# A change to a kernel

A Trainium2 kernel in raw Bass. Each change is traced through the code before it is run; then its result is given, and at the end why.

## The inputs

From the reference program:

~~~python
D_MODEL = 1024
BATCH = 1
SEQ = 512
DEPTH = 1
N_ATTN_HEADS = 8
HEAD_DIM = 64
ATTN_WIDTH = N_ATTN_HEADS * HEAD_DIM
POOL_WIDTH = D_MODEL - ATTN_WIDTH
POOL_WINDOWS = (2, 4, 8, 16)
N_POOL_GROUPS = len(POOL_WINDOWS)
POOL_GROUP = POOL_WIDTH // N_POOL_GROUPS
IN_WIDTH = 3 * ATTN_WIDTH + POOL_WIDTH
MOBA_BLOCK = 256
MOBA_TOPK = 3
QUERY_CHUNK = 32
D_FF = 4 * D_MODEL
EPS = 1e-6
N_MEM = 256
R_HEAD = 64
R_HEADS = D_MODEL // R_HEAD
R_WIDTH = R_HEADS * R_HEAD
R_LORA_W = 64
R_LORA_A = 64
R_LORA_G = 160
LNX_EPS = 64e-5
N_HEADS = 16
N_KV = 4
N_HG = N_HEADS // N_KV
CMP_BLOCK = 32
CMP_STRIDE = 16
CMP_HIDDEN = 256
SEL_BLOCK = 64
SEL_TOPK = 16
WINDOW = 512
Q_BLOCK = 32
FORCE_SCORE = 1e4
REL_BUCKETS = 32
REL_MAX_DIST = 128
CA_HEADS = 4
CA_HEAD_DIM = D_MODEL // CA_HEADS
D_FF_2 = 2816
CONV_W = 3
NORM_EPS = 1e-6
QK_EPS = 1e-6
RWKV_COLS = 3 * R_WIDTH + R_LORA_W + R_LORA_A + R_LORA_G
NSA_KV = N_KV * HEAD_DIM
GATE_COLS = 2 * D_MODEL
_drawn_inputs = setup_inputs
def setup_inputs(seed=0):
    out = dict(first_inputs(seed))
    for name, value in second_inputs(seed + 1).items():
        if name != "x":
            out[name + "_2"] = value
    return out
def setup_inputs(seed=0):
    import zlib
    import numpy as np
    out = dict(_drawn_inputs(seed))
    spreads = {}
    factors = {'norm_mix': 3.377,
     'pool_scale': 4.211,
     'norm_mlp': 2.721,
     'rel_bias_2': 195.312,
     'norm_mix_2': 4.297,
     'rwkv_w2_2': 4.836,
     'rwkv_a0_2': 4.141,
     'rwkv_kk_2': 44.296,
     'rwkv_ka_2': 5.61,
     'rwkv_lnx_w_2': 64.0,
     'rwkv_lnx_b_2': 64.0,
     'nsa_q_gain_2': 26.073,
     'nsa_k_gain_2': 26.021,
     'cmp_pe_k_2': 8.0,
     'cmp_pe_v_2': 26.664,
     'norm_cross_2': 8.0,
     'norm_mem_2': 8.0,
     'ca_q_gain_2': 8.0,
     'ca_k_gain_2': 8.0,
     'norm_ffn_2': 28.702,
     'ffn_conv_b_2': 38.498}
    for name, (base, spread) in spreads.items():
        noise = np.random.default_rng([zlib.crc32(name.encode()), seed]).standard_normal(out[name].shape)
        drawn = base * np.exp(spread * noise) if base else spread * noise
        out[name] = __import__('jax').numpy.asarray(drawn.astype(out[name].dtype))
    for name, factor in factors.items():
        out[name] = (out[name] * factor).astype(out[name].dtype)
    return out
~~~

## The kernel

This version passes the check below. Parts that the changes do not touch are left out, as marked.

~~~python
from contextlib import ExitStack
import concourse.bass as bass
import numpy as np
from concourse import mybir
F32 = mybir.dt.float32
F32R = mybir.dt.float32r
ACT = mybir.ActivationFunctionType
ALU = mybir.AluOpType
AX = mybir.AxisListType
P = 128
S = 512
D = 1024
DT_ = D // P
NT = S // P
HD = 64
H1 = 8
D_FF = 4096
N_MEM = 256
RH = 16
CH = 64
NCH = S // CH
NKV = 4
# ... lines 23 to 31 left out
RING = 4
SPLIT = 2
NA, NX = 3, 5
UNIT = 1024
# ... lines 36 to 69 left out
    at = 0
# ... lines 71 to 81 left out
VECS = {}
def vec_columns():
    at = 0
# ... lines 85 to 95 left out
        self.units = []
# ... lines 97 to 106 left out
    def take_acc(self, n=1):
        a = self.n_acc
        self.n_acc += n
        return a
    def take_aux(self, n=1):
        a = self.n_aux
        self.n_aux += n
        return a
    def take_unit(self, acc, n=UNIT):
        self.units.append((len(self.units), n, acc, None))
        return len(self.units) - 1
    def take_split(self, acc, n=UNIT, last=True):
# ... lines 119 to 123 left out
        g, _, last, used = self.split[m]
        self.split[m] = (g, acc, last, used)
        self.units[g] = (g, self.units[g][1], acc, m)
# ... lines 127 to 132 left out
        self.acc_full = sem("acc_full")
        self.acc_drained = [sem(f"acc_drained{b}") for b in range(NA)]
        self.aux_full = sem("aux_full")
        self.aux_drained = [sem(f"aux_drained{b}") for b in range(NX)]
# ... lines 137 to 167 left out
    def acc(self, t):
        return self.ps[:, t % NA, :]
    def aux(self, t):
        return self.ps[:, NA + t % NX, :]
    def wait_acc_full(self, eng, t):
        eng.wait_ge(self.acc_full, t + 1)
    def wait_acc_drained(self, eng, t):
        eng.wait_ge(self.acc_drained[t % NA], t // NA + 1)
    def open_acc(self, pe, t):
        if t >= NA:
            self.wait_acc_drained(pe, t - NA)
    def wait_aux_full(self, eng, t):
        eng.wait_ge(self.aux_full, t + 1)
    def wait_aux_drained(self, eng, t):
        eng.wait_ge(self.aux_drained[t % NX], t // NX + 1)
    def open_aux(self, pe, t):
        if t >= NX:
            self.wait_aux_drained(pe, t - NX)
    def weights(self, pe, g):
        pe.wait_ge(self.w_loaded[g % RING], 16 * (g // RING + 1))
        return self.wring[:, g % RING, :]
    def wait_split_used(self, eng, m):
        _, acc, last, used = self.split[m]
# ... lines 191 to 207 left out
    def split_product(self, pe, out, units, src, wait=False, m=P):
        at = 0
# ... lines 210 to 228 left out
    def const(self, name, lo=0, hi=P):
        at, n = CONST[name]
# ... lines 231 to 234 left out
    def __init__(self, k):
        self.k = k
        k.stages.append(self)
# ... lines 238 to 243 left out
    def scalar(self, act):
        pass
# ... lines 246 to 248 left out
    def __init__(self, k, t, n, eps, floor=False):
        self.k, self.t, self.n, self.eps, self.floor = k, t, n, eps, floor
        self.at = k.reserve("root", 1)
# ... lines 252 to 271 left out
    def __init__(self, k, src, dst, gain, wait_src, n=S, source=None, apart=False):
# ... lines 273 to 276 left out
        self.src, self.dst, self.gain, self.wait_src, self.n = src, dst, gain, wait_src, n
# ... lines 278 to 282 left out
    def wait_dst(self, pe, j):
        pe.wait_ge(self.k.xn_ready, self.ready0 + j + 1)
# ... lines 285 to 294 left out
    def scalar(self, act):
        for j in range(DT_ - 1 if self.gradual else 0, DT_):
            self.tile_scalar(act, j)
        if not self.apart:
            self.root.guess(act)
# ... lines 300 to 333 left out
    def __init__(self, k, name, x, gain, hi, lo, wait_src, source=None, power=1, squared=None):
        super().__init__(k)
        self.x, self.gain, self.hi, self.lo, self.wait_src, self.gradual = x, gain, hi, lo, wait_src, source is not None
# ... lines 337 to 340 left out
        self.hi_ready = k.sem(f"{name}_hi_ready")
# ... lines 342 to 390 left out
    def take(self, dve):
        k = self.k
        k.wait_aux_full(dve, self.t)
        dve.tensor_scalar(k.root_in[:, :], k.aux(self.t), EPS, None, ALU.add).then_inc(k.aux_drained[self.t % NX], 1)
# ... lines 395 to 409 left out
    def __init__(self, k, src, dst, gain, root, beside):
        super().__init__(k)
        self.src, self.dst, self.gain, self.root = src, dst, gain, root
        beside.norm = self
        self.ready0 = k.reserve("xn", DT_)
    def wait_dst(self, eng, j):
        eng.wait_ge(self.k.xn_ready, self.ready0 + j + 1)
# ... lines 417 to 426 left out
        self.x, self.gain, self.both, self.hi, self.lo, self.wait_src = x, gain, both, hi, lo, wait_src
# ... lines 428 to 430 left out
        self.hi_ready = k.sem(f"{name}_hi_ready")
# ... lines 432 to 455 left out
    def scalar(self, act):
        self.tile_scalar(act, DT_ - 1)
        self.k.act_tables(act, LN_EXP)
# ... lines 459 to 499 left out
        host.beside = self
        self.src, self.dst, self.gain, self.wait_src, self.n = src, dst, gain, wait_src, n
# ... lines 502 to 506 left out
    def wait_dst(self, eng, j):
        eng.wait_ge(self.k.xn_ready, self.ready0 + j + 1)
# ... lines 509 to 554 left out
    def __init__(self, k, outs, src, wait_src, drains, groups=(8,), kind="features", m=P, n=S):
        super().__init__(k)
        self.src, self.wait_src, self.drains, self.groups, self.kind, self.m, self.n = (
            src, wait_src, drains, groups, kind, m, n)
        self.outs, self.begin = outs, None
        self.ts, self.us = [], []
        for _ in range(outs):
# ... lines 562 to 567 left out
        for i, (t, units) in enumerate(zip(self.ts, self.us)):
# ... lines 569 to 599 left out
    def scalar(self, act):
        self.run(act, "scalar")
# ... lines 602 to 604 left out
    def __init__(self, k, name, src, hi, lo, wait_src, alone=False, lo_free=None):
        super().__init__(k)
        self.alone, self.lo_free = alone, lo_free
        self.src, self.hi, self.lo, self.wait_src = src, hi, lo, wait_src
        self.tiles = src.shape[1]
        self.hi_ready = k.sem(f"{name}_hi_ready")
# ... lines 611 to 615 left out
    def scalar(self, act):
        for j in range(self.tiles):
            self.wait_src(act, j)
            act.activation(self.hi[:, j, :], self.src[:, j, :], ACT.Copy).then_inc(self.hi_ready, 1)
# ... lines 620 to 634 left out
class SplitStage(Stage):
    def __init__(self, k, after):
        super().__init__(k)
        self.ts, self.us = [], []
        self.begun, self.then = after is not None, None
        if after is not None:
            after.then = self
    def take(self, n=UNIT, groups=1):
        t = self.k.take_acc()
        self.ts.append(t)
        sizes = [n] if groups == 1 else [kc * P for kc in groups]
        self.us.append([self.k.take_split(t, size, last=(i == len(sizes) - 1)) for i, size in enumerate(sizes)])
        return t
    def tensor(self, pe):
        pass
    def convert_first(self, eng, convert):
        if not self.begun:
            for u in self.us[0]:
                convert(eng, u)
    def convert_next(self, eng, convert, i):
# ... lines 655 to 666 stand in the diff
    def scalar(self, act):
        if self.host is None:
            self.convert(act)
class Ahead(Stage):
    def __init__(self, k):
        super().__init__(k)
        self.us = [k.take_split(None) for _ in range(SPLIT)]
    def scalar(self, act):
        for u in self.us:
            self.k.convert_hi(act, u)
# ... lines 677 to 679 left out
class SplitProject(SplitStage):
    def __init__(self, k, outs, src, drains, groups=1, wait=True, after=None, deferred=False):
        super().__init__(k, after)
        self.src, self.drains, self.wait, self.norm, self.deferred = src, drains, wait, None, deferred
        self.beside = None
        for _ in range(outs):
            self.take(groups=groups)
# ... lines 687 to 730 left out
    def scalar(self, act):
        self.run(act, "scalar", self.k.convert_hi)
def copy_out(k, dst, scale=1.0, m=P, n=S):
    def scalar(act, t):
        k.wait_acc_full(act, t)
        act.activation(dst, k.acc(t)[0:m, 0:n], ACT.Copy, scale=scale).then_inc(k.acc_drained[t % NA], 1)
    return {"scalar": scalar}
def copy_tokens(k, dst, m, blocks=NT):
    def scalar(act, t):
        k.wait_acc_full(act, t)
        src = k.acc(t)[:, 0:blocks * m].rearrange("p (b m) -> p b m", m=m)
        act.activation(dst, src, ACT.Copy).then_inc(k.acc_drained[t % NA], 1)
    return {"scalar": scalar}
def scale_out(k, dst, gain):
    def scalar(act, t):
        k.wait_acc_full(act, t)
        act.activation(dst, k.acc(t), ACT.Copy, scale=gain).then_inc(k.acc_drained[t % NA], 1)
    return {"scalar": scalar}
def add_residual(k, x):
    def vector(dve, t):
        k.wait_acc_full(dve, t)
        dve.tensor_tensor(x, x, k.acc(t), ALU.add).then_inc(k.acc_drained[t % NA], 1)
    return {"vector": vector}
# ... lines 754 to 758 left out
def add_scaled(k, x, root, tmp, dst=None):
# ... lines 760 to 765 left out
class Hidden:
    def __init__(self, k, hi, lo, tmp):
        self.k, self.hi, self.lo, self.tmp = k, hi, lo, tmp
        self.relu_ready = k.sem("mlp_relu_ready")
        self.hi_ready = k.sem("mlp_hi_ready")
        self.squared = k.sem("mlp_squared")
        self.lo_ready = k.sem("mlp_lo_ready")
    def drain(self, n):
        k = self.k
        relu, square = self.tmp[:, n % 2, :], self.tmp[:, 2 + n % 2, :]
        hi, lo = self.hi[n // 8 % 2][:, n % 8, :], self.lo[n // 8 % 2][:, n % 8, :]
# ... lines 777 to 793 left out
    def __init__(self, hidden, g):
        self.hidden, self.first = hidden, 8 * g
        self.hi, self.lo = hidden.hi[g % 2], hidden.lo[g % 2]
        self.drains = [hidden.drain(8 * g + i) for i in range(8)]
# ... lines 798 to 801 left out
class Load(Stage):
    def __init__(self, k, x, consts, vecs, weights):
        super().__init__(k)
        self.x, self.consts, self.vecs, self.w = x, consts, vecs, weights
    def sync(self, sp):
        k = self.k
        sp.dma_start(k.vecs[:, :], self.vecs).then_inc(k.vec_loaded, 16)
        for g, n, _, _ in k.units:
# ... lines 810 to 814 left out
            if g >= RING:
                _, _, acc, split = k.units[g - RING]
# ... lines 817 to 823 left out
class Pool(Stage):
    def __init__(self, k, u, sums, mixed, cat, u_ts):
        super().__init__(k)
        self.u, self.sums, self.mixed, self.cat, self.u_ts = u, sums, mixed, cat, u_ts
        self.ts = [k.take_acc() for _ in range(4)]
        self.g = k.take_unit(self.ts[-1], 4 * P)
        self.mixed_ready = k.sem("pool_mixed_ready")
    def gpsimd(self, pool):
# ... lines 832 to 834 left out
        for g in range(4):
# ... lines 836 to 843 left out
            mean = s[:, (g + 1) % 2, :]
# ... lines 845 to 868 left out
    def __init__(self, q, keys, values, table, gate=None, compressed=None, first=True, last=True, ready=()):
        self.q, self.keys, self.values, self.table, self.gate, self.compressed = q, keys, values, table, gate, compressed
        self.first, self.last, self.ready = first, last, ready
# ... lines 872 to 875 left out
class Attention(Stage):
    def __init__(self, k, name, units, dst, buf):
        super().__init__(k)
        self.units, self.dst, self.b = units, dst, buf
# ... lines 880 to 1008 left out
        b, at = self.b, slice(2 * i, 2 * i + 2)
# ... lines 1010 to 1046 left out
    def exps(self, act, u, i):
# ... lines 1048 to 1061 left out
    def scalar(self, act):
        n = len(self.units)
        copy = lambda dst, src: act.activation(dst, src, ACT.Copy)
# ... lines 1065 to 1097 left out
class CompressedSoftmax(Stage):
    def __init__(self, k, q, keys, table, gates, mx, wait_q, waits, wait_table):
        super().__init__(k)
        self.q, self.keys, self.table, self.gates, self.mx, self.wait_q, self.waits = (
            q, keys, table, gates, mx, wait_q, waits)
        self.wait_table = wait_table
        self.ts = [k.take_acc() for _ in range(4)]
# ... lines 1105 to 1128 left out
    def vector(self, dve):
        k, n = self.k, HQ * NT
        self.wait_table(dve)
        for b, t in enumerate(self.ts):
            k.wait_acc_full(dve, t)
            x = self.table[:, 8 * (b // 2) + b % 2:8 * (b // 2) + 8:2, :]
            dve.tensor_tensor(x, x, k.acc(t)[:, 0:4 * NT * NCMP].rearrange("p (h n) -> p h n", h=4), ALU.add).then_inc(k.acc_drained[t % NA], 1)
# ... lines 1136 to 1151 left out
    def scalar(self, act):
        act.wait_ge(self.shifted, 1)
        x = row(self.table)
        act.activation(x, x, ACT.Exp).then_inc(self.p_ready, 1)
class ProjectNorm(Stage):
    def __init__(self, k, outs, src, wait_src, raw, dst, gain, mean, span=1, n=S, eps=EPS, beside=None):
        super().__init__(k)
# ... lines 1159 to 1164 stand in the diff
                self.ts.append(t)
                self.us.append(k.take_unit(t))
            if i == 0 and beside is not None:
                beside.move_mean()
# ... lines 1169 to 1173 left out
    def wait_dst(self, eng, i):
        eng.wait_ge(self.k.xn_ready, self.ready0 + i + 1)
    def tensor(self, pe):
        k = self.k
        for i in range(self.outs + 1):
            if i < self.outs:
# ... lines 1180 to 1186 left out
                mm.then_inc(k.acc_full, 1)
            if i == 0 and self.beside is not None:
                self.beside.mean(pe)
            if i >= 1 and i % self.span == 0:
# ... lines 1191 to 1197 left out
                mm.then_inc(k.acc_full, 1)
    def scalar(self, act):
        k = self.k
        k.act_tables(act, LN_EXP)
# ... lines 1202 to 1207 stand in the diff
                    act.wait_ge(k.square_used, self.beside.used0 + DT_ - 1)
                if i >= 4:
                    k.wait_acc_full(act, self.mt[(i - 4) // self.span])
                act.activation(k.square[:, i % 4, 0:self.n], k.acc(t)[:, 0:self.n], ACT.Square).then_inc(
                    k.square_ready, 1)
                act.wait_ge(k.square_ready, self.sq0 + i + 1)
                act.nop().then_inc(k.acc_drained[t % NA], 1)
            if i == 0 and self.beside is not None:
# ... lines 1216 to 1224 stand in the diff
                dve.scalar_tensor_tensor(self.dst(i), self.raw(i), self.gain(i), r, ALU.mult, ALU.mult).then_inc(
                    k.xn_ready, 1)
class BiasTables(Stage):
# ... lines 1228 to 1232 left out
        self.ts = [k.take_acc() for _ in range(2)]
# ... lines 1234 to 1238 left out
    def tensor(self, pe):
        k, o = self.k, self.operands
        pe.wait_ge(o.ready, 2)
        for half, t in enumerate(self.ts):
# ... lines 1243 to 1245 left out
            pe.matmul(k.acc(t)[0:HQ, :], o.rows[:, HQ:2 * HQ], hot, start=False, stop=True).then_inc(k.acc_full, 1)
    def scalar(self, act):
        k = self.k
        for half, t in enumerate(self.ts):
            k.wait_acc_full(act, t)
            act.activation(self.line[:, half * S:(half + 1) * S], k.acc(t)[0:HQ, :], ACT.Copy).then_inc(
                k.acc_drained[t % NA], 1)
    def gpsimd(self, pool):
# ... lines 1254 to 1267 left out
        for i, n in enumerate(self.SHOWN):
            c0 = S - P * (i + 1) + 31
            pool.tensor_copy(self.comp[:, :, i * NCMP:i * NCMP + n], self.wide[:, :, c0:c0 + 16 * (n - 1) + 1:16]).then_inc(
                self.comp_ready, 1)
# ... lines 1272 to 1281 stand in the diff
                self.us.append([ahead.us[i]])
                k.bind_split(ahead.us[i], self.ts[i])
            elif i < outs:
# ... lines 1285 to 1290 stand in the diff
        self.sq0 = k.reserve("square", outs)
        self.ready0 = k.reserve("xn", outs)
    def wait_dst(self, eng, i):
        eng.wait_ge(self.k.xn_ready, self.ready0 + i + 1)
    def tensor(self, pe):
        k = self.k
        for i in range(self.outs + 1):
# ... lines 1298 to 1303 stand in the diff
                for r in range(self.span):
                    j = i - self.span + r
                    pe.wait_ge(k.square_ready, self.sq0 + j + 1)
                    mm = pe.matmul(k.acc(t), k.const(self.mean), k.square[:, j % 4, :], start=(r == 0),
                                   stop=(r == self.span - 1))
# ... lines 1309 to 1323 stand in the diff
                if i >= 4:
                    k.wait_acc_full(act, self.mt[(i - 4) // self.span])
# ... lines 1326 to 1345 stand in the diff
                        k.xn_ready, 1)
            if self.beside is not None:
                self.beside.vector_step(dve, i)
class TableRows(Stage):
    def __init__(self, k, rel, rel_last, bucket, tab, hot_in, hot, rows, wait_free):
# ... lines 1351 to 1357 left out
        self.hi_ready = k.sem("bias_rows_hi_ready")
# ... lines 1359 to 1374 left out
    def scalar(self, act):
        act.wait_ge(self.tab_ready, 2)
        act.activation(self.rows[:, 0:HQ], self.tab[:, 2, :], ACT.Copy).then_inc(self.hi_ready, 1)
        act.wait_ge(self.hot_loaded, 16)
        act.activation(self.hot, self.hot_in, ACT.Copy).then_inc(self.ready, 1)
class Compress(Stage):
    def __init__(self, k, src, swapped, raw_ready, staged, raw, tmp, hid, keys_raw, key_norm, keys, values):
        super().__init__(k)
        self.src, self.swapped, self.raw_ready, self.staged = src, swapped, raw_ready, staged
        self.raw, self.tmp, self.hid = raw, tmp, hid
        self.keys_raw, self.key_norm, self.keys, self.values = keys_raw, key_norm, keys, values
# ... lines 1386 to 1392 left out
        for _ in range(2):
            self.ht.append(k.take_acc())
            self.hu.append([k.take_unit(self.ht[-1]) for _ in range(4)])
        self.tt = [k.take_aux() for _ in range(2)]
# ... lines 1397 to 1406 left out
    def vector(self, dve):
        k = self.k
        for b in range(2):
            self.raw_ready(dve, b)
            first = VECS[("pe_k", "pe_v")[b]]
# ... lines 1412 to 1529 left out
    def __init__(self, k, src, dst, waits):
        super().__init__(k)
        self.src, self.dst, self.waits = src, dst, waits
        self.done = k.sem("keys_spread")
# ... lines 1534 to 1544 left out
    def __init__(self, k, g, wait):
        super().__init__(k)
        self.g, self.wait = g, wait
# ... lines 1548 to 1551 left out
    def __init__(self, k, y, xn, merged, tanh, first, wait_merged=None, after=None):
        super().__init__(k, after)
        self.y, self.xn, self.merged, self.tanh, self.first, self.wait_merged = y, xn, merged, tanh, first, wait_merged
        for _ in range(2 * DT_):
# ... lines 1556 to 1592 left out
    def __init__(self, k, xn, rkv, zwa, zg, aa, bb, end, lora, tmp, stream, normed, after=None):
        super().__init__(k, after)
        self.xn, self.rkv, self.zwa, self.zg, self.aa, self.bb, self.end = xn, rkv, zwa, zg, aa, bb, end
        self.lora, self.tmp, self.stream, self.normed = lora, tmp, stream, normed
# ... lines 1597 to 1603 left out
        self.at = {i: n for n, i in enumerate(self.order)}
        self.st = k.take_aux()
# ... lines 1606 to 1648 left out
    def wait_scaled(self, eng, q=7):
        eng.wait_ge(self.aa_done, q + 1)
        eng.wait_ge(self.rest_done, q + 1)
    def wait_keys(self, eng, q):
        eng.wait_ge(self.aa_done, q + 1)
        eng.wait_ge(self.bb_done, q + 1)
# ... lines 1655 to 1767 left out
        dst, t, z = self.dst(i), self.ts[n], k.square[0:m, 2 + n % 2, :]
# ... lines 1769 to 1792 left out
        _, kx, _ = self.rkv
# ... lines 1794 to 1853 left out
        rr, kx, _ = self.rkv
# ... lines 1855 to 1868 left out
class RwkvScan(Stage):
# ... lines 1870 to 1877 left out
        self.prep, self.buf, self.ra = prep, buf, ra
# ... lines 1879 to 1994 left out
        def copy(t, dst):
            k.wait_aux_full(act, t)
            act.activation(dst, k.aux(t).rearrange("p (a b) -> p a b", b=CH), ACT.Copy).then_inc(
                k.aux_drained[t % NX], 1)
# ... lines 1999 to 2109 left out
    def weigh(self, dve, c):
        k, b = self.k, self.buf
        r, kx, _ = (self.chunk(x, c) for x in self.prep.rkv)
# ... lines 2113 to 2122 left out
class RwkvOutput(Stage):
# ... lines 2124 to 2134 left out
        self.us = [k.take_unit(self.gt[-1]), k.take_unit(self.gt[-1])]
# ... lines 2136 to 2171 left out
    def vector(self, dve):
        k = self.k
        for p in range(9):
            if p < 8:
                y, t = self.y[:, p, :], self.mt[p]
                k.wait_acc_full(dve, t)
                dve.tensor_tensor(y, y, k.acc(t), ALU.subtract).then_inc(k.acc_drained[t % NA], 1)
            if p:
# ... lines 2180 to 2182 left out
                dve.nop().then_inc(self.var_ready, 1)
                dve.nop().then_inc(k.acc_drained[t % NA], 1)
        for half in range(2):
# ... lines 2186 to 2191 left out
            for p in range(4 * half, 4 * half + 4):
                y = self.y[:, p, :]
                k.after_dve(dve, dve.scalar_tensor_tensor(y, y, k.vec("lnx_w", p), self.root[:, p, :], ALU.mult, ALU.mult))
                k.after_dve(dve, dve.scalar_tensor_tensor(y, y, k.vec("lnx_b", p), self.bonus[:, p, :], ALU.add, ALU.add))
                t = self.gt[p]
                k.wait_acc_full(dve, t)
# ... lines 2198 to 2248 stand in the diff
                mm.then_inc(k.acc_full, 1)
            if h + 2 < 4:
                self.scores(pe, h + 2)
# ... lines 2252 to 2260 stand in the diff
        k, b = self.k, self.buf
        dve.wait_ge(self.p_ready, 4 * (h + 1))
        inv = b.inv[:, h % 2, :]
        k.after_dve(dve, dve.reciprocal(inv, b.sum[:, h % 2, :]))
        for i in range(NT):
# ... lines 2266 to 2306 stand in the diff
    def __init__(self, k, xs, hi, lo, abuf, t0, t1, out, after=None):
        super().__init__(k, after)
        self.xs, self.hi, self.lo, self.abuf, self.t0, self.t1, self.out = xs, hi, lo, abuf, t0, t1, out
        for _ in range(2 * FT2):
            self.take()
        self.at, self.bt = self.ts[0::2], self.ts[1::2]
        self.conv_ready = k.sem("conv_ready")
        self.tanh_ready = k.sem("silu_tanh_ready")
        self.hi_ready = k.sem("ffn_hi_ready")
        self.lo_ready = k.sem("ffn_lo_ready")
    def wait_hi(self, eng, j):
        eng.wait_ge(self.hi_ready, j + 1)
    def wait_lo(self, eng, j):
        eng.wait_ge(self.lo_ready, j + 1)
    def tensor(self, pe):
        k = self.k
        for i, t in enumerate(self.ts):
            k.open_acc(pe, t)
            k.split_product(pe, k.acc(t), self.us[i], self.xs, wait=(i == 0))
# ... lines 2326 to 2380 left out
    def __init__(self, k, name, dst, src, waits):
        super().__init__(k)
        self.dst, self.src, self.waits = dst, src, waits
        self.done = k.sem(name)
# ... lines 2385 to 2390 left out
class Alibi(Stage):
    def __init__(self, k, table):
        super().__init__(k)
        self.table = table
        self.ready = k.sem("alibi_ready")
    def scalar(self, act):
        k = self.k
        act.wait_ge(k.const_loaded, 16)
        for h in range(H1):
            act.activation(self.table[:, h, :], k.const("neg_dist"), ACT.Copy,
                           scale=float(2.0 ** (-8.0 * (h + 1) / H1))).then_inc(self.ready, 1)
class Store(Stage):
    def __init__(self, k, out, wait_x):
        super().__init__(k)
        self.out, self.wait_x = out, wait_x
        self.stored = k.sem("out_stored")
# ... lines 2407 to 2412 left out
    def __init__(self, view, slots, ct, small):
        slots = [view(at, [TRI_N]) for at in slots]
        self.p, self.pt = (slots[0:2], slots[2:4]), slots[4:6]
        self.ct = view(ct, [S], parts=64)
        self.negmax, self.sum, self.inv = (view(small + 16 * i, [2, 2 * NT]) for i in range(3))
class CrossBuffers:
    def __init__(self, view, at):
        self.p = view(at, [2, NT * N_MEM])
        self.pt = view(at + 2048, [2 * S])
        self.max, self.negmax, self.sum, self.inv = (view(at + 3072 + 8 * i, [2, NT]) for i in range(4))
def build(nc, x, consts, vecs, weights, bucket, rel, rel_last, mem, lora_in, out):
    with ExitStack() as ctx:
# ... lines 2425 to 2428 left out
        k.w_hi = ctx.enter_context(nc.sbuf_tensor("w_hi", [P, SPLIT, UNIT], F32R))
        k.w_lo = ctx.enter_context(nc.sbuf_tensor("w_lo", [P, SPLIT, UNIT], F32R))
# ... lines 2431 to 2445 left out
        def view_r(name, at, shape):
# ... lines 2447 to 2466 left out
        def tiles(ap):
            return lambda j: ap[:, j, :]
# ... lines 2469 to 2479 left out
        xn32 = view(31840, [DT_, S])
# ... lines 2481 to 2487 left out
        pu = SplitProject(k, 4, n1, [scaled_out(k, u1[:, i, 16:16 + S], 1.0, k.root[:, :]) for i in range(4)], wait=False,
                          after=pq)
# ... lines 2490 to 2595 left out
        keys, values = view(37848, [124]), view(37972, [NKV, HD], parts=64)
# ... lines 2597 to 2600 left out
        ahead = Ahead(k)
        def gate_tanh():
            def scalar(act, t):
                k.wait_acc_full(act, t)
                act.activation(gate, k.acc(t)[:, 0:NT * 48].rearrange("p (b m) -> p b m", m=48), ACT.Tanh,
                               scale=0.5).then_inc(k.acc_drained[t % NA], 1)
# ... lines 2607 to 2623 left out
        for pair in range(DT_):
# ... lines 2625 to 2630 left out
            for b in range(2):
                at = 6 * pair + 1 + b
                pairs.append(HeadPair(q2[:, pair, :], kd[b][:, g, :],
# ... lines 2634 to 2636 left out
                                      first=(b == 0), last=(b == 1), ready=ready if b == 0 else ()))
# ... lines 2638 to 2640 left out
        mem_t = view(32768, [DT_, N_MEM])
        load_mem = Move(k, "mem_loaded", mem_t, mem, [lambda e: at2.wait_out(e, DT_ - 1)])
        xs7 = SplitTiles(k, "gate2_input", xn, view_r("gate2_input_hi", 8192, [DT_, S]),
                         view_r("gate2_input_lo", 12288, [DT_, S]), lambda e, j: at2.wait_out(e, DT_ - 1))
        ys2 = SplitTiles(k, "nsa_y", q2, view_r("nsa_y_hi", 24576, [DT_, S]), view_r("nsa_y_lo", 28672, [DT_, S]),
                         lambda e, j: at2.wait_out(e, DT_ - 1))
        bn = Gated(k, ys2, xs7, merged, tanh, first=False,
                   wait_merged=lambda e: [k.wait_acc_drained(e, t) for t in br.bt], after=begin_gated2)
        ms = SplitTiles(k, "merged", merged, view_r("merged_hi", 16384, [DT_, S]), view_r("merged_lo", 4096, [DT_, S]),
                        lambda e, c: e.wait_ge(k.merged_ready, c + 1))
        def add_half(i):
            def vector(dve, t):
# ... lines 2653 to 2655 left out
                dve.scalar_tensor_tensor(k.x[:, i, :], k.acc(t), 0.5, k.x[:, i, :], ALU.mult, ALU.add).then_inc(
                    k.acc_drained[t % NA], 1)
            return {"vector": vector}
        pm = SplitProject(k, 8, ms, [add_half(i) for i in range(8)], after=bn)
        nm = NormBeside(k, pm, mem_t, mem_t, "norm_mem", lambda e, j: load_mem.wait_done(e), N_MEM)
        xn32 = view(8192, [DT_, S])
        nx = Norm(k, k.x, xn32, "norm_cross", drained(pm), source=pm, apart=True)
        q3, k3 = view(12288, [DT_, S]), view(16384, [DT_, N_MEM])
# ... lines 2664 to 2684 stand in the diff
                     view(36868, [2, S]), view(35844, [2, S]), k.square[:, 0:2], after=pco)
        pf = SplitProject(k, 8, ff, [add_scaled(k, k.x[:, i, :], k.root[:, :], (k.root_y, k.root_in)[i % 2][:, :]) for i in range(8)],
                          groups=(8, 8, 6), after=ff)
        Store(k, out, drained(pf))
        def scaled_gain(dve):
            dve.tensor_scalar(gain8[:, :], k.vec("q_gain"), 0.125, None, ALU.mult).then_inc(gain_ready, 1)
            first, second = (k.vecs[:, VECS[n]:VECS[n] + DT_] for n in ("norm_final", "norm_mix_2"))
            dve.tensor_tensor(both_gains, first, second, ALU.mult).then_inc(gain_ready, 1)
# ... lines 2693 to 2696 left out
        def _(sp):
# ... lines 2698 to 2700 left out
        def _(pe):
# ... lines 2702 to 2704 left out
        def _(dve):
# ... lines 2706 to 2710 left out
        def _(act):
# ... lines 2712 to 2714 left out
        def _(pool_engine):
# ... lines 2716 to 2718 left out
def tiled(w, m=P):
    kt = w.shape[0] // P
    return [w[:, i:i + m].reshape(kt, P, -1).transpose(1, 0, 2).reshape(P, -1) for i in range(0, w.shape[1], m)]
# ... lines 2722 to 2727 left out
def stream(a):
# ... lines 2729 to 2759 left out
    units += queries[SPLIT:SPLIT + 1] + [np.concatenate([ck, cv], axis=1)] + queries[SPLIT + 1:]
    units += tiled(part["ks"]) + tiled(part["kw"]) + tiled(part["vs"]) + tiled(part["vw"])
    for gw, bw in zip(tiled(part["m1"]), tiled(a["w_branch_nsa_2"][0])):
# ... lines 2763 to 2769 stand in the diff
    for t in tiled(a["ffn_down_2"][0]):
        units += cut_units(t, (8, 8, 6))
    return units
# ... lines 2773 to 2814 left out
~~~

## The check

Each version is built for the chip and then run in the instruction-level simulator with its race detector on. The run must end, and the outputs must be finite and agree with the reference within bounds. A version can fail by a data race, a semaphore race, a deadlock, NaN or inf, wrong values, a read of memory that it has not written, or a refusal by the build. The simulator fills memory that was never written with NaN and refuses most reads of bytes that still belong to an earlier tile. The race detector takes semaphore waits and drains, with what follows from them, as order. Queue order serves between TensorE's matmuls and transposes, except in the row-tile case below; on another engine it does not order a compute instruction's write after an earlier compute instruction's read, whatever the distance. It also counts as data races, when nothing orders them, two engines on one PSUM bank and 32-partition quadrant, reads included; two matmuls from different row tiles of one tiling mode into one bank and quadrant; and two Pool instructions in which different Q7 cores both read or both write the same 16 partitions, the cores being counted from each operand's start partition. A wait on an engine's compute instruction covers its earlier compute instructions. Most reads of SBUF or PSUM bytes last written under another tensor's name are refused, padding included.

## Change 1, to the kernel above

~~~diff
--- before.py
+++ after.py
@@ -655,12 +655,15 @@
         for u in self.us[i + 1] if i + 1 < len(self.us) else self.then.us[0] if self.then else []:
             convert(eng, u)
 class Begin(SplitStage):
-    def __init__(self, k, host=None):
+    def __init__(self, k, host=None, inside=False):
         super().__init__(k, None)
-        self.host = host
+        self.host, self.inside = host, inside
         if host is not None:
             host.begin = self
     def vector(self, dve):
+        if not self.inside:
+            self.convert_rest(dve)
+    def convert_rest(self, dve):
         self.convert_next(dve, self.k.convert_lo, -1)
     def convert(self, act):
         self.convert_next(act, self.k.convert_hi, -1)
@@ -1159,6 +1162,7 @@
         self.outs, self.src, self.wait_src, self.raw, self.dst, self.gain, self.mean, self.span, self.n = (
             outs, src, wait_src, raw, dst, gain, mean, span, n)
         self.ts, self.us, self.mt, self.roots, self.beside = [], [], [], [], beside
+        self.begin = self.hosted = None
         for i in range(outs + 1):
             if i < outs:
                 t = k.take_acc()
@@ -1202,6 +1206,8 @@
         for i in range(self.outs + 1):
             if i < self.outs:
                 t = self.ts[i]
+                if self.begin is not None and i == self.outs - 1:
+                    self.begin.convert(act)
                 k.wait_acc_full(act, t)
                 act.activation(self.raw(i), k.acc(t)[:, 0:self.n], ACT.Copy)
                 if i == 0 and self.beside is not None:
@@ -1216,9 +1222,13 @@
                 self.beside.root.guess(act)
             if i >= 1 and i % self.span == 0:
                 self.roots[i // self.span - 1].guess(act)
+            if self.hosted is not None:
+                self.hosted.scalar_step(act, i)
     def vector(self, dve):
         k = self.k
         for a, root in enumerate(self.roots):
+            if self.begin is not None and a == len(self.roots) - 1:
+                self.begin.convert_rest(dve)
             root.take_mean(dve)
             r = root.refine(dve)
             for i in range(a * self.span, (a + 1) * self.span):
@@ -1272,10 +1282,11 @@
     def wait_ready(self, eng):
         eng.wait_ge(self.comp_ready, NT)
 class SplitProjectNorm(SplitStage):
-    def __init__(self, k, outs, src, raw, dst, gain, mean, span=1, after=None, ahead=None, beside=None):
+    def __init__(self, k, outs, src, raw, dst, gain, mean, span=1, after=None, ahead=None, beside=None, filler=None):
         super().__init__(k, after)
         self.outs, self.src, self.raw, self.dst, self.gain, self.mean, self.span = outs, src, raw, dst, gain, mean, span
         self.mt, self.roots, self.ahead, self.beside = [], [], len(ahead.us) if ahead else 0, beside
+        self.filler = filler
         for i in range(outs + 1):
             if i < self.ahead:
                 self.ts.append(k.take_acc())
@@ -1285,6 +1296,8 @@
                 self.take()
             if i == self.ahead and beside is not None:
                 beside.take_last_weights()
+            if i == outs and filler is not None:
+                filler.take()
             if i >= 1 and i % span == 0:
                 self.mt.append(k.take_acc())
                 self.roots.append(InverseRoot(k, self.mt[-1], S, EPS))
@@ -1298,6 +1311,8 @@
             if i < self.outs:
                 k.open_acc(pe, self.ts[i])
                 k.split_product(pe, k.acc(self.ts[i]), self.us[i], self.src, wait=(i == 0))
+            elif self.filler is not None:
+                self.filler.product(pe, 0)
             if i >= 1 and i % self.span == 0:
                 t = self.mt[i // self.span - 1]
                 k.open_acc(pe, t)
@@ -1309,15 +1324,16 @@
                 mm.then_inc(k.acc_full, 1)
             if self.beside is not None:
                 self.beside.tensor_step(pe, i)
+    def convert_second(self, eng, convert):
+        if not self.ahead:
+            self.convert_first(eng, convert)
+            self.convert_next(eng, convert, 0)
     def scalar(self, act):
         k = self.k
-        if not self.ahead:
-            self.convert_first(act, k.convert_hi)
+        self.convert_second(act, k.convert_hi)
         k.act_tables(act, LN_EXP)
         for i in range(self.outs + 1):
             if i < self.outs:
-                if i + 1 >= self.ahead:
-                    self.convert_next(act, k.convert_hi, i)
                 t = self.ts[i]
                 k.wait_acc_full(act, t)
                 act.activation(self.raw(i), k.acc(t), ACT.Copy)
@@ -1326,20 +1342,25 @@
                 act.activation(k.square[:, i % 4, :], k.acc(t), ACT.Square).then_inc(k.square_ready, 1)
                 act.wait_ge(k.square_ready, self.sq0 + i + 1)
                 act.nop().then_inc(k.acc_drained[t % NA], 1)
+            elif self.filler is not None:
+                self.filler.copy(act, 0)
+            if i + 2 <= self.outs:
+                self.convert_next(act, k.convert_hi, i + 1)
             if i >= 1 and i % self.span == 0:
                 self.roots[i // self.span - 1].guess(act)
             if self.beside is not None:
                 self.beside.scalar_step(act, i)
     def vector(self, dve):
         k = self.k
-        if not self.ahead:
-            self.convert_first(dve, k.convert_lo)
+        self.convert_second(dve, k.convert_lo)
         for i in range(self.outs + 1):
-            if i < self.outs and i + 1 >= self.ahead:
-                self.convert_next(dve, k.convert_lo, i)
-            if i >= 1 and i % self.span == 0:
+            normed = i >= 1 and i % self.span == 0
+            if normed:
                 root = self.roots[i // self.span - 1]
                 root.take_mean(dve)
+            if i + 2 <= self.outs:
+                self.convert_next(dve, k.convert_lo, i + 1)
+            if normed:
                 r = root.refine(dve)
                 for j in range(i - self.span, i):
                     dve.scalar_tensor_tensor(self.dst(j), self.raw(j), self.gain(j), r, ALU.mult, ALU.mult).then_inc(
@@ -2198,51 +2219,95 @@
                 dve.tensor_tensor(y, y, k.acc(t), ALU.mult).then_inc(k.acc_drained[t % NA], 1)
     def wait_out(self, eng, c):
         self.k.wait_acc_drained(eng, self.gt[c])
+class HostedTiles(SplitTiles):
+    def __init__(self, k, host, name, src, hi, lo, wait_src, first=2):
+        super().__init__(k, name, src, hi, lo, wait_src, alone=True)
+        host.hosted, self.first = self, first
+    def scalar(self, act):
+        pass
+    def scalar_step(self, act, i):
+        at = 2 * (i - self.first)
+        for j in range(at, at + 2) if 0 <= at < self.tiles else ():
+            self.wait_src(act, j)
+            act.activation(self.hi[:, j, :], self.src[:, j, :], ACT.Copy).then_inc(self.hi_ready, 1)
+class MemoryValues:
+    def __init__(self, k, src, dst):
+        self.k, self.src, self.dst = k, src, dst
+        self.ts, self.us = [], []
+    def take(self):
+        self.ts.append(self.k.take_acc())
+        self.us.append(self.k.take_unit(self.ts[-1]))
+    def product(self, pe, i):
+        k, t = self.k, self.ts[i]
+        k.open_acc(pe, t)
+        w = k.weights(pe, self.us[i]).rearrange("p (c m) -> p c m", m=P)
+        for b in range(N_MEM // P):
+            for c in range(DT_):
+                mm = pe.matmul(k.acc(t)[:, b * P:(b + 1) * P], self.src[:, c, b * P:(b + 1) * P], w[:, c, :],
+                               start=(c == 0), stop=(c == DT_ - 1))
+        mm.then_inc(k.acc_full, 1)
+    def copy(self, act, i):
+        k, t = self.k, self.ts[i]
+        k.wait_acc_full(act, t)
+        act.activation(self.dst[:, :, i * P:(i + 1) * P], k.acc(t)[:, 0:N_MEM].rearrange("p (b m) -> p b m", m=P),
+                       ACT.Copy).then_inc(k.acc_drained[t % NA], 1)
+    def wait(self, eng, i):
+        self.k.wait_acc_drained(eng, self.ts[i])
 class CrossAttention(Stage):
-    def __init__(self, k, q, keys, values, out, buf, waits):
+    BEHIND_TURNS = ((2,), (3,), (4, 5), (6, 7))
+    def __init__(self, k, q, keys, values, tiles, out, buf, wait_q, wait_keys):
         super().__init__(k)
-        self.q, self.keys, self.values, self.out, self.buf, self.waits = q, keys, values, out, buf, waits
+        self.q, self.keys, self.values, self.tiles, self.out, self.buf, self.wait_q, self.wait_keys = (
+            q, keys, values, tiles, out, buf, wait_q, wait_keys)
+        self.begin = None
         self.st, self.tt, self.ot = [], [], []
-        for h in range(2):
-            self.st.append([k.take_acc(), k.take_acc()])
+        self.st.append([k.take_aux(), k.take_aux()])
+        tiles.take()
+        self.st.append([k.take_aux(), k.take_aux()])
         for h in range(4):
-            self.tt.append([k.take_acc(), k.take_acc()])
+            self.tt.append([k.take_aux(), k.take_aux()])
+            for _ in self.BEHIND_TURNS[h]:
+                tiles.take()
             self.ot.append([k.take_acc(), k.take_acc()])
             if h + 2 < 4:
-                self.st.append([k.take_acc(), k.take_acc()])
+                self.st.append([k.take_aux(), k.take_aux()])
         self.max_ready = k.sem("cross_max_ready")
         self.p_ready = k.sem("cross_probs_ready")
         self.scaled = k.sem("cross_probs_scaled")
     def scores(self, pe, h):
         k = self.k
+        self.wait_q(pe, 2 * h + 1)
         for i, t in enumerate(self.st[h]):
-            k.open_acc(pe, t)
+            k.open_aux(pe, t)
             for j in range(2):
                 for c in range(2):
                     tok = slice((2 * i + j) * P, (2 * i + j + 1) * P)
-                    mm = pe.matmul(k.acc(t)[:, j * N_MEM:(j + 1) * N_MEM], self.q[:, 2 * h + c, tok],
+                    mm = pe.matmul(k.aux(t)[:, j * N_MEM:(j + 1) * N_MEM], self.q[:, 2 * h + c, tok],
                                    self.keys[:, 2 * h + c, :], start=(c == 0), stop=(c == 1))
-            mm.then_inc(k.acc_full, 1)
+            mm.then_inc(k.aux_full, 1)
     def tensor(self, pe):
         k, b = self.k, self.buf
-        for w in self.waits:
-            w(pe)
+        self.wait_keys(pe)
         self.scores(pe, 0)
+        self.tiles.product(pe, 1)
         self.scores(pe, 1)
         for h in range(4):
             pe.wait_ge(self.scaled, h + 1)
             p = b.p[:, h % 2, :]
             for j, t in enumerate(self.tt[h]):
-                k.open_acc(pe, t)
+                k.open_aux(pe, t)
                 for i in range(NT):
-                    mm = pe.transpose(k.acc(t)[:, i * P:(i + 1) * P], p[:, i * N_MEM + j * P:i * N_MEM + (j + 1) * P],
+                    mm = pe.transpose(k.aux(t)[:, i * P:(i + 1) * P], p[:, i * N_MEM + j * P:i * N_MEM + (j + 1) * P],
                                       k.const("ident"))
-                mm.then_inc(k.acc_full, 1)
+                mm.then_inc(k.aux_full, 1)
+            for i in self.BEHIND_TURNS[h]:
+                self.tiles.product(pe, i)
             for c, t in enumerate(self.ot[h]):
                 k.open_acc(pe, t)
+                self.tiles.wait(pe, 2 * h + c)
                 for j in range(2):
                     if c == 0:
-                        k.wait_acc_drained(pe, self.tt[h][j])
+                        k.wait_aux_drained(pe, self.tt[h][j])
                     at = h * 256 + c * P
                     mm = pe.matmul(k.acc(t), self.values[:, j, at:at + P], b.pt[:, j * S:(j + 1) * S],
                                    start=(j == 0), stop=(j == 1))
@@ -2252,9 +2317,9 @@
     def maxima(self, dve, h):
         k, b = self.k, self.buf
         for i, t in enumerate(self.st[h]):
-            k.wait_acc_full(dve, t)
+            k.wait_aux_full(dve, t)
             k.after_dve(dve, dve.tensor_reduce(b.max[:, h % 2, 2 * i:2 * i + 2],
-                                               k.acc(t).rearrange("p (j n) -> p j n", n=N_MEM), AX.X, ALU.max))
+                                               k.aux(t).rearrange("p (j n) -> p j n", n=N_MEM), AX.X, ALU.max))
         dve.tensor_scalar(b.negmax[:, h % 2, :], b.max[:, h % 2, :], -1.0 / 16, None, ALU.mult).then_inc(
             self.max_ready, 1)
     def scale(self, dve, h):
@@ -2266,41 +2331,45 @@
             seg = b.p[:, h % 2, i * N_MEM:(i + 1) * N_MEM]
             last = dve.tensor_scalar(seg, seg, inv[:, i:i + 1], None, ALU.mult)
         last.then_inc(self.scaled, 1)
+    def move_out(self, dve, h):
+        k = self.k
+        for c, t in enumerate(self.ot[h]):
+            k.wait_acc_full(dve, t)
+            dve.tensor_copy(self.out[:, 2 * h + c, :], k.acc(t)).then_inc(k.acc_drained[t % NA], 1)
     def vector(self, dve):
-        k = self.k
-        self.maxima(dve, 0)
-        self.maxima(dve, 1)
-        self.scale(dve, 0)
         for h in range(4):
-            if h + 1 < 4:
-                self.scale(dve, h + 1)
-            for c, t in enumerate(self.ot[h]):
-                k.wait_acc_full(dve, t)
-                dve.tensor_copy(self.out[:, 2 * h + c, :], k.acc(t)).then_inc(k.acc_drained[t % NA], 1)
-            if h + 2 < 4:
-                self.maxima(dve, h + 2)
+            self.maxima(dve, h)
+            self.scale(dve, h)
+            if h:
+                self.move_out(dve, h - 1)
+        self.begin.convert_rest(dve)
+        self.move_out(dve, 3)
     def exps(self, act, h):
         k, b = self.k, self.buf
         act.wait_ge(self.max_ready, h + 1)
         for i in range(NT):
             t = self.st[h][i // 2]
-            src = k.acc(t)[:, (i % 2) * N_MEM:(i % 2 + 1) * N_MEM]
+            src = k.aux(t)[:, (i % 2) * N_MEM:(i % 2 + 1) * N_MEM]
             act.activation(b.p[:, h % 2, i * N_MEM:(i + 1) * N_MEM], src, ACT.Exp, scale=1.0 / 16,
                            bias=b.negmax[:, h % 2, i:i + 1], accum_out=b.sum[:, h % 2, i:i + 1]).then_inc(
                                self.p_ready, 1)
             if i % 2:
                 act.wait_ge(self.p_ready, 4 * h + i + 1)
-                act.nop().then_inc(k.acc_drained[t % NA], 1)
+                act.nop().then_inc(k.aux_drained[t % NX], 1)
     def scalar(self, act):
         k, b = self.k, self.buf
         self.exps(act, 0)
-        self.exps(act, 1)
+        self.tiles.copy(act, 1)
         for h in range(4):
             for j, t in enumerate(self.tt[h]):
-                k.wait_acc_full(act, t)
-                act.activation(b.pt[:, j * S:(j + 1) * S], k.acc(t), ACT.Copy).then_inc(k.acc_drained[t % NA], 1)
-            if h + 2 < 4:
-                self.exps(act, h + 2)
+                k.wait_aux_full(act, t)
+                act.activation(b.pt[:, j * S:(j + 1) * S], k.aux(t), ACT.Copy).then_inc(k.aux_drained[t % NX], 1)
+            if h + 1 < 4:
+                self.exps(act, h + 1)
+            for i in self.BEHIND_TURNS[h]:
+                self.tiles.copy(act, i)
+                if i == 6:
+                    self.begin.convert(act)
     def wait_out(self, eng, c):
         self.k.wait_acc_drained(eng, self.ot[c // 2][c % 2])
 class ConvFfn(SplitStage):
@@ -2664,21 +2733,18 @@
         v3, o3 = view(18432, [2, D]), view(24576, [DT_, S])
         pk = ProjectNorm(k, 8, tiles(mem_t), nm.wait_dst, tiles(k3), tiles(k3),
                          lambda i: k.vec("ca_k_gain", i % 2), "ones256", span=2, n=N_MEM, beside=nx)
-        xs8 = SplitTiles(k, "cross_input", xn32, view_r("cross_input_hi", 28672, [DT_, S]),
-                         view_r("cross_input_lo", 20480, [DT_, S]), nx.wait_dst)
-        pv3 = Project(k, 8, tiles(mem_t), nm.wait_dst,
-                      [copy_tokens(k, v3[:, :, i * P:(i + 1) * P], P, blocks=2) for i in range(8)], kind="tokens",
-                      n=N_MEM)
-        begin_cross = Begin(k, pv3)
+        xs8 = HostedTiles(k, pk, "cross_input", xn32, view_r("cross_input_hi", 28672, [DT_, S]),
+                          view_r("cross_input_lo", 20480, [DT_, S]), nx.wait_dst)
+        begin_cross = Begin(k, pk, inside=True)
+        mv = MemoryValues(k, mem_t, v3)
         pq3 = SplitProjectNorm(k, 8, xs8, tiles(q3), tiles(q3), lambda i: k.vec("ca_q_gain", i % 2), "ones256", span=2,
-                               after=begin_cross)
+                               after=begin_cross, filler=mv)
         buf3 = CrossBuffers(view, 28672)
-        ca = CrossAttention(k, q3, k3, v3, o3, buf3,
-                            [lambda pe: pk.wait_dst(pe, 7), lambda pe: pq3.wait_dst(pe, 7),
-                             lambda pe: [k.wait_acc_drained(pe, t) for t in pv3.ts]])
+        ca = CrossAttention(k, q3, k3, v3, mv, o3, buf3, pq3.wait_dst, lambda pe: pk.wait_dst(pe, 7))
+        begin_out3 = Begin(k, ca, inside=True)
         os3 = SplitTiles(k, "cross_out", o3, view_r("cross_out_hi", 20480, [DT_, S]),
                          view_r("cross_out_lo", 32768, [DT_, S]), ca.wait_out)
-        pco = SplitProject(k, 8, os3, [add_residual(k, k.x[:, i, :]) for i in range(8)], after=pq3)
+        pco = SplitProject(k, 8, os3, [add_residual(k, k.x[:, i, :]) for i in range(8)], after=begin_out3)
         xs5 = DeferredNorm(k, "ffn_input", k.x, "norm_ffn", view_r("ffn_input_hi", 4096, [DT_, S]),
                            view_r("ffn_input_lo", 8192, [DT_, S]), drained(pco), source=pco)
         ff = ConvFfn(k, xs5, view_r("ffn_hi", 12288, [FT2, S]), view_r("ffn_lo", 23552, [FT2, S]), view(34816, [2, 2 + S]),
@@ -2763,7 +2829,7 @@
         units += [gw, bw]
     units += tiled(a["w_mix_out_2"][0])
     wkv = a["ca_wkv_2"][0]
-    units += tiled(wkv[:, 0:1024]) + tiled(wkv[:, 1024:2048]) + tiled(a["ca_wq_2"][0]) + tiled(a["ca_wo_2"][0])
+    units += tiled(wkv[:, 0:1024]) + tiled(a["ca_wq_2"][0]) + tiled(wkv[:, 1024:2048]) + tiled(a["ca_wo_2"][0])
     up = a["ffn_up_2"][0]
     for gw, bw in zip(tiled(up[:, 0:D_FF2]), tiled(up[:, D_FF2:])):
         units += [gw, bw]
~~~

### Trace

Step 1. Hunks in order.
- `Begin`: `inside` flag and `convert_rest`, so a host can run the DVE conversion.
- `ProjectNorm`: `begin` and `hosted`; converts the next split unit in trip 7 (ACT) and before the last root (DVE); steps hosted tiles after each ACT trip.
- `SplitProjectNorm`: `filler`, one more acc and unit at i == outs; conversions run one unit earlier.
- `HostedTiles`: ACT writes cross_input_hi (28672..32767) inside pk.
- `MemoryValues`: eight acc tiles, eight unsplit units; reads mem_t (32768..34815), writes v3 (18432..20479).
- `CrossAttention`: scores and transposes move to aux banks; value tiles are interleaved; DVE/ACT order changes.
- `build`: pv3 removed, `begin_out3` added. Weight list order becomes keys, wq, values, wo.

Step 2. Does the weight stream match the takes? pk takes 8. Neither `Begin` takes a unit. pq3 takes 8 split units, and `filler.take()` at i=8 takes v0. `ca` takes v1, then (2), (3), (4,5), (6,7). pco takes the wo units. The new line `tiled(wkv[:, 0:1024]) + tiled(a["ca_wq_2"][0]) + tiled(wkv[:, 1024:2048]) + tiled(a["ca_wo_2"][0])` is that order.

Step 3. Which units are converted when? Begin's `convert_next(…, -1)` has empty `us`, so it yields `then.us[0]`, wq0. pq3's `convert_second` skips the first (begun) and converts us[1]. Trip 0 calls `convert_next(…,1)`, us[2]; trip 3 gives us[5]; trip 5 gives us[7]; trip 6 asks for index 8, so `then`, which is None for pq3. With `ahead` of two, trip 0 gives us[2], so none is lost or repeated. us[i+2] needs the slot of us[i]; on ACT, ts[i] was already full, and on DVE nothing PE needs for ts[i] lies behind that conversion. wq0's ring slot needs pk unit 4, and wo0's needs v4.

Step 4. Conversion beside `take_last_weights`: us[6] now converts at the end of trip 4 rather than at trip 5. Its ring slot follows the extra unit. The deciding body of the beside stage is left out; this is a residual risk for a hang.

Step 5. Acc order and drains in pq3. Tail order is ts6, mt2, ts7, v0, mt3, both in `__init__` and in `tensor`, where `filler.product(pe, 0)` precedes the mean. With NA=3, v0 waits for ts6 and mt3 waits for mt2, drained by DVE at trip 6 through `take_mean`. DVE takes the mean before converting, so mt0 does not wait on the conversion. `acc_full` counts keep their order.

Step 6. Hosted tiles. `at = 2 * (i - 2)` gives pairs 0-1 at i=2, 4-5 at i=4 and 6-7 at i=5; trips 0, 1, 6, 7 and 8 give none. Can ACT hang at i=2 on `nx.wait_dst`? DVE's nx work needs its mean, which PE issues after trip 0 (`self.beside.mean(pe)`), and the guess, which ACT makes at i=0. Neither is behind i=2. The written region held nsa_y_lo, read by PE in bn; the pm sums that nx reads are later PE work, so xn_ready covers those reads. The `lo` half and the meaning of `alone` are left out.

Step 7. Value product. Stationary `self.src[:, c, b*P:(b+1)*P]` is 128x128, moving `w[:, c, :]` is 128 columns, output columns b*128. Each b group ends before the next start, so the PSUM page of the Trainium skill, where first_mm clears bits and not data, leaves group 0 intact. mem_t was already waited on by PE in pk. The copy reads [P,2,128] from 256 columns into v3's [P,2,128] slice. The old owner of 18432..20479, merged_hi, was finished reading with pm.

Step 8. Aux order. Takes: st0 = a,a+1; st1 = a+2,3; tt0 = a+4,5; st2 = a+6,7; tt1 = a+8,9; st3 = a+10,11; tt2 = a+12,13; tt3 = a+14,15. PE issues scores 0, scores 1, tt0, scores 2, tt1, scores 3, tt2, tt3: equal. With NX=5, a+5 waits for st0[0] (exps 0); a+7 waits for st1[0] (exps 1, after the tt0 copy); a+9 waits for tt0[0]; a+12 waits for st2[1] (exps 2). All are reachable.

Step 9. Acc order in ca: v1=A, v2=A+1, o0=A+2,3, v3=A+4, o1=A+5,6, v4,v5=A+7,8, o2=A+9,10, v6,v7=A+11,12, o3=A+13,14. A+5 waits for A+2: DVE moves o0 out after `scale(1)`, which needs exps(1), issued after tt0's copies. A+8 waits for A+5: `move_out(1)` follows `scale(2)`; exps(2) needs `maxima(2)`, whose scores preceded h=1 on PE. A+12 waits for A+9: `move_out(2)` precedes `convert_rest`. A+13 waits for A+10, freed by the same move, and tile 6 is copied before `begin.convert(act)`. wo0 was loadable once v4 finished. No cycle.

Step 10. Are value columns ready? Output c of head h reads columns `h * 256 + c * P`, tile 2h+c, and `self.tiles.wait(pe, 2 * h + c)` precedes it. Head 3, c=1 waits for tile 7, copied after the conversion.

Step 11. Reuse of buf3. p at 28672 overlays cross_input_hi. exps(0) follows max_ready, which follows aux_full of st0, hence all pq3 matmuls. exps(2) rewrites p[0] after st2 full, later than the tt0 transposes. pt is rewritten by tt1 copies after aux_full of tt1, later than o0's matmuls; PE reads pt after `wait_aux_drained`. DVE rewrites max[0], negmax[0] and inv[0] at h=2: p_ready orders the max and negmax readers, and `scaled`, through PE and st2, orders inv.

Step 12. Two engines on one aux bank? `maxima` ends both reductions before max_ready; ACT reads only after that and frees the bank by a nop behind a p_ready wait. Scores wait per head with `self.wait_q(pe, 2 * h + 1)`, covering q tiles 2h and 2h+1.

Step 13. mem_t now lives into ca, while cross_out_lo starts at 32768. Tile 0's `wait_out` alone only proves o0 drained, which would be too early. But lo needs hi, and ACT writes hi only after ca's scalar part, whose `copy(act, 7)` waited for v7's acc_full; DVE is likewise past o3. The last mem_t read is therefore complete, whichever engine makes lo. cross_out_hi at 20480 overlays cross_input_lo, read only in pq3.

Step 14. Weighing: no fault was found in the printed lines. The riskiest new access is mem_t read late under the coming cross_out_lo write, closed by `k.wait_acc_full(act, t)` in `copy(act, 7)` ahead of the hi tiles. What remains is the unseen beside stage with earlier conversions and the `alone` mode. The forecast is that the check passes.

Verdict before the run: it passes the check (chance of passing: 82 in 100).

### Result

The version passed the check. It also gave the right result on a Trainium2 chip.

## Why change 1 passed

A near version deadlocked:

~~~text
DeadlockException: Deadlock detected!
simulate(): machine quiescent with 31 timeline(s) still parked — deadlock:
  core 0 I-11137: parked on SemWait { wait: SyncWait { sync_type: semaphore, id: 102, ant_name: Some("acc_drained1"), wait_mode: sem_ge_imm, wait_value: Some(85), wait_reg: None }, receive_overhead_ns: 29 }
  core 0 I-16055: parked on SemWait { wait: SyncWait { sync_type: semaphore, id: 243, ant_name: Some("cross_probs_ready"), wait_mode: sem_ge_imm, wait_value: Some(8), wait_reg: None }, receive_overhead_ns: 7 }
[cut]
~~~

From that version to this one (the hunks that bear on the fault; 3 others are left out):

~~~diff
--- before.py
+++ after.py
@@ -2262,14 +2262,14 @@
         self.begin = None
         self.st, self.tt, self.ot = [], [], []
-        self.st.append([k.take_acc(), k.take_acc()])
+        self.st.append([k.take_aux(), k.take_aux()])
         tiles.take()
-        self.st.append([k.take_acc(), k.take_acc()])
+        self.st.append([k.take_aux(), k.take_aux()])
         for h in range(4):
-            self.tt.append([k.take_acc(), k.take_acc()])
+            self.tt.append([k.take_aux(), k.take_aux()])
             for _ in self.BEHIND_TURNS[h]:
                 tiles.take()
             self.ot.append([k.take_acc(), k.take_acc()])
             if h + 2 < 4:
-                self.st.append([k.take_acc(), k.take_acc()])
+                self.st.append([k.take_aux(), k.take_aux()])
         self.max_ready = k.sem("cross_max_ready")
         self.p_ready = k.sem("cross_probs_ready")
@@ -2279,11 +2279,11 @@
         self.wait_q(pe, 2 * h + 1)
         for i, t in enumerate(self.st[h]):
-            k.open_acc(pe, t)
+            k.open_aux(pe, t)
             for j in range(2):
                 for c in range(2):
                     tok = slice((2 * i + j) * P, (2 * i + j + 1) * P)
-                    mm = pe.matmul(k.acc(t)[:, j * N_MEM:(j + 1) * N_MEM], self.q[:, 2 * h + c, tok],
+                    mm = pe.matmul(k.aux(t)[:, j * N_MEM:(j + 1) * N_MEM], self.q[:, 2 * h + c, tok],
                                    self.keys[:, 2 * h + c, :], start=(c == 0), stop=(c == 1))
-            mm.then_inc(k.acc_full, 1)
+            mm.then_inc(k.aux_full, 1)
     def tensor(self, pe):
         k, b = self.k, self.buf
@@ -2296,9 +2296,9 @@
             p = b.p[:, h % 2, :]
             for j, t in enumerate(self.tt[h]):
-                k.open_acc(pe, t)
+                k.open_aux(pe, t)
                 for i in range(NT):
-                    mm = pe.transpose(k.acc(t)[:, i * P:(i + 1) * P], p[:, i * N_MEM + j * P:i * N_MEM + (j + 1) * P],
+                    mm = pe.transpose(k.aux(t)[:, i * P:(i + 1) * P], p[:, i * N_MEM + j * P:i * N_MEM + (j + 1) * P],
                                       k.const("ident"))
-                mm.then_inc(k.acc_full, 1)
+                mm.then_inc(k.aux_full, 1)
             for i in self.BEHIND_TURNS[h]:
                 self.tiles.product(pe, i)
@@ -2356,5 +2356,5 @@
             if i % 2:
                 act.wait_ge(self.p_ready, 4 * h + i + 1)
-                act.nop().then_inc(k.acc_drained[t % NA], 1)
+                act.nop().then_inc(k.aux_drained[t % NX], 1)
     def scalar(self, act):
         k, b = self.k, self.buf
@@ -2363,6 +2363,6 @@
         for h in range(4):
             for j, t in enumerate(self.tt[h]):
-                k.wait_acc_full(act, t)
-                act.activation(b.pt[:, j * S:(j + 1) * S], k.acc(t), ACT.Copy).then_inc(k.acc_drained[t % NA], 1)
+                k.wait_aux_full(act, t)
+                act.activation(b.pt[:, j * S:(j + 1) * S], k.aux(t), ACT.Copy).then_inc(k.aux_drained[t % NX], 1)
             if h + 1 < 4:
                 self.exps(act, h + 1)
~~~

The exposed place is transpose pair 0. `scalar` now copies both `tt[0]` tiles before `exps(act, 1)`, so PE must open both without a drain that `exps(act, 1)` supplies.

Here scores and transposes use aux slots, and NX is 5. With st0 = a, a+1, st1 = a+2, a+3 and tt0 = a+4, a+5, `open_aux` of a+5 waits only for a, drained by `exps(act, 0)`. Later openings, such as a+11 on a+6 and a+15 on a+10, need exps that ACT issues before its own first read of the tile being opened (a+11 is a score tile read by `exps(act, 3)`, a+15 a transpose tile that is copied).

In the near version they shared acc, NA = 3: st0 = A, A+1; v1 = A+2; st1 = A+3, A+4; tt0 = A+5, A+6. Opening A+6 waits for A+3, drained only by `exps(act, 1)`, which sits on ACT behind the copy of A+6. DVE's `scale` for h = 1 waits for `4 * (h + 1)` = 8, the parked `cross_probs_ready` value. The parked `acc_drained1` at 85 decodes to tile 3·84 + 1 = 253, likely A+3. The message prints no engine names, so that pairing is likely.

The rule comes from the code: `open_acc` and `open_aux` wait for the tile NA or NX earlier, and an engine's queue is issued in order.

The trace in hindsight. The forecast was right. Step 8 decided it: it listed the aux tiles, and its "a+5 waits for st0[0] (exps 0)" is exactly the wait that keeps PE off `exps(act, 1)`. Step 9's acc chain recounts correctly too: A+5 on A+2, A+8 on A+5, A+12 on A+9.

Step 4 left the beside stage open, step 6 the `alone` mode, and step 13's "lo needs hi" rested on left-out lines. The pass settles these for the simulated run. The separate chip run gave the right result, which does not prove every ordering.

To carry over. When a change moves an engine's drain of one tile behind its copy of a later tile, subtract the ring depth from each later tile's number and check that the awaited drain is issued before the first wait that needs that later tile. Repeat this whenever tiles change rings.
